# A change to a kernel

A Trainium2 kernel in Tile for eight cores. Each change is traced through the code before it is run; then its result is given, and at the end why.

## The inputs

From the reference program:

~~~python
D_MODEL = 1024
BATCH = 1
SEQ = 1024
DEPTH = 2
CTX_LEN = 256
GRID_W = 64
N_MIXERS = 2
EPS = 1e-6
N_MOD = 6
POOL_WINDOWS = (2, 4, 8, 16)
POOL_GROUPS = 4
POOL_GROUP_DIM = D_MODEL // POOL_GROUPS
MLSTM_HEADS = 8
MLSTM_V_DIM = D_MODEL // MLSTM_HEADS
MLSTM_QK_DIM = MLSTM_V_DIM // 2
MLSTM_QK_WIDTH = MLSTM_HEADS * MLSTM_QK_DIM
MLSTM_V_WIDTH = MLSTM_HEADS * MLSTM_V_DIM
MLSTM_IN_WIDTH = 2 * MLSTM_QK_WIDTH + 2 * MLSTM_V_WIDTH + 4 * MLSTM_HEADS
MLSTM_CHUNK = 64
D_FF = ((8 * D_MODEL // 3 + 255) // 256) * 256
CONV_K = 3
N_POOL_LAYERS = (DEPTH + 1) // 2
N_MLSTM_LAYERS = DEPTH // 2
kernel_name = 'hybrid_pool_mlstm_dit_block'
_drawn_inputs = setup_float32
def setup_float32(seed: int = 0) -> dict:
    key = jax.random.key(0)
    ks = jax.random.split(key, 20)
    nrm = jax.random.normal
    f32 = jnp.float32
    b_gate = jnp.concatenate([0.1 * nrm(ks[10], (N_MLSTM_LAYERS, 2 * MLSTM_HEADS), f32),
                              3.0 + 0.5 * nrm(ks[11], (N_MLSTM_LAYERS, 2 * MLSTM_HEADS), f32)], axis=-1)
    return {
        'x': nrm(ks[0], (BATCH, SEQ, D_MODEL), f32),
        'c': nrm(ks[1], (BATCH, D_MODEL), f32),
        'ctx': nrm(ks[2], (BATCH, CTX_LEN, D_MODEL), f32),
        'c_ctx': nrm(ks[3], (D_MODEL,), f32),
        'mod_w': nrm(ks[4], (DEPTH, D_MODEL, N_MOD * D_MODEL), f32) * D_MODEL ** -0.5,
        'mod_b': 0.02 * nrm(ks[5], (DEPTH, N_MOD * D_MODEL), f32),
        'norm_g': 1.0 + 0.05 * nrm(ks[6], (DEPTH, 4, D_MODEL), f32),
        'pool_w': nrm(ks[7], (N_POOL_LAYERS, POOL_GROUPS, POOL_GROUP_DIM, POOL_GROUP_DIM), f32) * POOL_GROUP_DIM ** -0.5,
        'pool_scale': 1.0 + 0.05 * nrm(ks[8], (N_POOL_LAYERS, D_MODEL), f32),
        'mlstm_w_in': nrm(ks[9], (N_MLSTM_LAYERS, D_MODEL, MLSTM_IN_WIDTH), f32) * D_MODEL ** -0.5,
        'mlstm_b_gate': b_gate,
        'mlstm_conv_w': nrm(ks[12], (N_MLSTM_LAYERS, CONV_K, CONV_K, 1, 2 * MLSTM_QK_WIDTH), f32) / CONV_K,
        'mlstm_conv_b': 0.02 * nrm(ks[13], (N_MLSTM_LAYERS, 2 * MLSTM_QK_WIDTH), f32),
        'mlstm_w_out': nrm(ks[14], (N_MLSTM_LAYERS, MLSTM_V_WIDTH, D_MODEL), f32) * MLSTM_V_WIDTH ** -0.5,
        'ffn_w_in': nrm(ks[15], (DEPTH, D_MODEL, 2 * D_FF), f32) * D_MODEL ** -0.5,
        'ffn_conv_w': nrm(ks[16], (DEPTH, CONV_K, CONV_K, 1, D_FF), f32) / CONV_K,
        'ffn_conv_b': 0.02 * nrm(ks[17], (DEPTH, D_FF), f32),
        'ffn_w_out': nrm(ks[18], (DEPTH, D_FF, D_MODEL), f32) * D_FF ** -0.5,
    }
def setup_float32(seed=0):
    import zlib
    import numpy as np
    out = dict(_drawn_inputs(seed))
    spreads = {}
    factors = {'ctx': 2.817, 'mlstm_conv_b': 5.006, 'ffn_conv_b': 5.22}
    for name, (base, spread) in spreads.items():
        noise = np.random.default_rng([zlib.crc32(name.encode()), seed]).standard_normal(out[name].shape)
        drawn = base * np.exp(spread * noise) if base else spread * noise
        out[name] = jnp.asarray(drawn.astype(out[name].dtype))
    for name, factor in factors.items():
        out[name] = (out[name] * factor).astype(out[name].dtype)
    return out
def setup_inputs():
    return {k: jnp.asarray(v).astype(jnp.bfloat16) for k, v in setup_float32(0).items()}
~~~

## The kernel

This version passes the check below. Parts that the changes do not touch are left out, as marked.

~~~python
import contextlib
import numpy as np
from concourse import mybir
import concourse.bass as bass
from concourse.replica_groups import get_cc_xor_peer_info
bf16 = mybir.dt.bfloat16
f32 = mybir.dt.float32
AF = mybir.ActivationFunctionType
ALU = mybir.AluOpType
GROUPS = [list(range(8))]
EPS = 1e-6
FW = (128, 128, 96)
FOFF = (0, 128, 256)
def input_shard_spec():
    s8 = ("core_a", "core_b", "hbm")
    return {
        "x": (None, s8, None),
        "mod_w": (None, None, s8),
        "mod_b": (None, s8),
        "ffn_conv_w": (None, None, None, None, s8),
        "ffn_conv_b": (None, s8),
    }
def _pool_matrix(n, win):
    pos = np.arange(n)
    lo = np.clip(pos - win // 2, 0, n)
    hi = np.clip(pos - win // 2 + win, 0, n)
    m = np.zeros((n, n), np.float32)
    for t in range(n):
        m[lo[t]:hi[t], t] = np.float32(1.0) / np.float32(hi[t] - lo[t])
        m[t, t] -= 1.0
    return m
# ... lines 32 to 70 left out
    trib = np.where(s[:, None] >= s[None, :], -1.0, 0.0)
    cf = np.concatenate([eye, edir, q, trif, trib], 1).astype(np.float32)
    return cb.astype(ml_dtypes.bfloat16), mc.astype(ml_dtypes.bfloat16), cf
def kernel(tc, ins, outs):
    nc = tc.nc
    with contextlib.ExitStack() as st:
        _body(tc, nc, ins, outs, st)
def _body(tc, nc, ins, outs, st):
# ... lines 79 to 82 left out
    ET = mybir.EngineType
    order = [None]
    def manual(*more):
        if order[0] is not None:
            order[0].__exit__(None, None, None)
        order[0] = tc.manual_schedule(engines={ET.PE, ET.Activation, ET.SP, *more})
        order[0].__enter__()
    st.callback(lambda: order[0].__exit__(None, None, None))
    manual()
    def T(shape, dt, name, tag=None):
        return pool.tile(shape, dt, name=name, tag=tag or name)
    def W(shape, dt, name):
        return (work1 if name in ("th", "zz", "sq", "yg", "rsl") else work).tile(shape, dt, name=name, tag=name)
    def PS(name="ps"):
        return psum.tile([128, 512], f32, name=name, tag="bank")
    def after(dma, inst):
        tc.add_manual_dep(
            dma.ins, inst.ins.name,
            mybir.DependencyInfo(mybir.DependencyClass.Sync, mybir.DependencyReason.DATA),
            reason="prefetch order")
    def coll(out, in_, stream=None, **kw):
        with tc.collective(replica_groups=GROUPS, shared_outs=[out], sems=1, stream=stream) as cc:
            (sem,) = cc.sems
            n = cc.remote_dma_broadcast_einops(out, in_, remote_sem=sem, **kw)
            cc.wait_inc(sem, n, acquire=[out])
    def coll_pieces(outs_, ins_, stream, **kw):
        with tc.collective(replica_groups=GROUPS, shared_outs=outs_, sems=len(outs_), stream=stream) as cc:
            n = [cc.remote_dma_broadcast_einops(o, i, remote_sem=sem, **kw)
                 for o, i, sem in zip(outs_, ins_, cc.sems)]
            for o, k, sem in zip(outs_, n, cc.sems):
                cc.wait_inc(sem, k, acquire=[o])
    mm = nc.tensor.matmul
    def warm(n):
        p = PS()
        for i in range(n):
            mm(p[:], lhsT=cb[:, 0:128], rhs=cb[:, 128:640], start=True, stop=True)
    act = nc.scalar.activation
    V = nc.vector
# ... lines 121 to 124 left out
    def table(name):
        nc.scalar.preload_act_table_set(name)
    EXPLN, SILU, EXPTANH = "natural_log_exp_and_others", "silu_and_others", "exp_and_others"
    RSQRT = "abs_reciprocal_sqrt_and_small"
# ... lines 129 to 133 left out
    modw = [T([128, 8, 768], bf16, "modw0", "modw"), None]
# ... lines 135 to 163 left out
    identb = cb[:, 0:128]
# ... lines 165 to 168 left out
    identf = cf[:, 0:128]
# ... lines 170 to 174 left out
    wvog = T([128, 8, 260], bf16, "wvog")
# ... lines 176 to 183 left out
    for g in range(4):
        nc.sync.dma_start(out=bgate[:, g:g + 1],
                          in_=ins["mlstm_b_gate"][0:1, bass.ds(pid + 8 * g, 1)].to_broadcast([128, 1]))
    def load_mlstm(gate):
        ds = [nc.sync.dma_start(out=cb[:, 640:2048], in_=cb_d[:, 640:2048]),
              nc.sync.dma_start(out=cf[:], in_=cf_d[:, :]),
              nc.sync.dma_start(out=wqk[:, :, 0:64], in_=mwi[:, :, bass.ds(pid * 64, 64)]),
              nc.sync.dma_start(out=wqk[:, :, 64:128], in_=mwi[:, :, bass.ds(pid * 64 + 512, 64)]),
              nc.sync.dma_start(out=wvog[:, :, 0:128], in_=mwi[:, :, bass.ds(pid * 128 + 1024, 128)]),
              nc.sync.dma_start(out=wvog[:, :, 132:260], in_=mwi[:, :, bass.ds(pid * 128 + 2048, 128)])]
        for g in range(4):
            nc.sync.dma_start(out=wvog[:, :, 128 + g:129 + g], in_=mwi[:, :, bass.ds(pid + (3072 + 8 * g), 1)])
        for d in ds:
            after(d, gate)
# ... lines 198 to 201 left out
    one1 = T([1, 128], f32, "one1")
# ... lines 203 to 226 left out
    def mod_vectors(l):
        p = PS()
        for i in range(6):
            for k in range(8):
                mm(p[:, 2 * i:2 * i + 2], lhsT=modw[l][:, k, 128 * i:128 * i + 128], rhs=sT[:, k, :],
                   start=(k == 0), stop=(k == 7))
        mv = W([128, 6, 2], f32, "mv")
        V.tensor_tensor(mv[:], p[:, 0:12].rearrange("p (i v) -> p i v", v=2),
                        mbc[:, 6 * l:6 * l + 6].unsqueeze(2).to_broadcast([128, 6, 2]), op=ALU.add)
        coll(mods[l][:].rearrange("p j k v -> p (j k v)").rearrange("p (r f) -> p r f", r=8),
             mv[:].rearrange("p i v -> p (i v)"), stream="mod", repeat="R p f -> S p R f")
# ... lines 238 to 242 left out
    def G(l, j):
        return ng[:, (l * 4 + j) * 8:(l * 4 + j) * 8 + 8]
# ... lines 245 to 247 left out
    def mlstm_consts():
        for tap in range(9):
            nc.gpsimd.tensor_scalar(mdiag[:, tap, :], identb, mcol[:, tap:tap + 1], None, op0=ALU.mult)
        nc.gpsimd.tensor_copy(bg[:], bgate[:])
    fdc = T([128, 3, 3, 128], bf16, "fdc0", "fdc")
    def build_ctx_diag():
        for ft in range(3):
            for dx in range(3):
                nc.gpsimd.tensor_scalar(fdc[0:FW[ft], ft, dx, 0:FW[ft]], identb[0:FW[ft], 0:FW[ft]],
                                        fcw[0:FW[ft], ft, 3 + dx:4 + dx], None, op0=ALU.mult)
    NT = 160
    XT = T([128, 8, NT], f32, "XT")
    def rms_tok(src, n, name):
        junk = W([128, 8, 160], bf16, "sq")[:].rearrange("p k t -> p (k t)")[:, 0:1024]
        ss = T([128, 1], f32, name + "ss")
        act(junk[0:n], src[:], AF.Square, accum_out=ss[0:n])
        act(ss[0:n], ss[0:n], AF.Abs_reciprocal_sqrt, scale=1.0 / 1024, bias=epst[0:n])
        return ss
# ... lines 266 to 271 left out
    DTG = ((0, 1, 2), (3, 4, 5), (6, 7))
    def yview(p, n, nt):
        return p[:, 0:n * nt].rearrange("p (k t) -> p k t", t=nt)
# ... lines 275 to 290 left out
    def gvec(name, l, j, gj, one_plus):
        t = T([128, 8, 2], f32, name)
        gb = G(l, gj).unsqueeze(2).to_broadcast([128, 8, 2])
        if one_plus:
            gs1_inst.append(V.scalar_tensor_tensor(t[:], mods[l][:, j], 1.0, gb, op0=ALU.add, op1=ALU.mult))
        else:
            V.tensor_tensor(t[:], mods[l][:, j], gb, op=ALU.mult)
        return t
# ... lines 299 to 302 left out
    w0 = (nc.sync.dma_start(out=wg[0][:], in_=fwin[0][:, :, bass.ds(pid * 352 + 2816, 352)]),
          nc.sync.dma_start(out=wu[0][:], in_=fwin[0][:, :, bass.ds(pid * 352, 352)]))
# ... lines 305 to 328 left out
    def shift(l, j):
        t = T([128, 8, 2], bf16, "shb%d%d" % (l, j))
        V.tensor_copy(t[:], mods[l][:, j])
        return t
    def ffn_bias(l, sh=None):
        sh = sh or shift(l, 3)
        p = PS()
        for h, w in enumerate((wg[l], wu[l])):
            for ft in range(3):
                for k in range(8):
                    mm(p[0:FW[ft], 2 * (3 * h + ft):2 * (3 * h + ft) + 2], lhsT=w[:, k, FOFF[ft]:FOFF[ft] + FW[ft]],
                       rhs=sh[:, k, :], start=(k == 0), stop=(k == 7))
        t = T([128, 2, 3, 2], f32, "fb%d" % l)
        pv = p[:, 0:12].rearrange("p (h f v) -> p h f v", h=2, f=3)
        def store(copy=V.tensor_copy):
            copy(t[:, :, 0:2], pv[:, :, 0:2])
            copy(t[0:96, :, 2], pv[0:96, :, 2])
        return t, store
# ... lines 347 to 358 left out
    def rstd_from(pss, nt, name):
        r = W([128, nt], bf16, name)
        act(r[:], pss[:, 0:nt], AF.Abs_reciprocal_sqrt, scale=1.0 / 1024, bias=epst[:])
        return r
    PIECES = ((0,), (1,), (2, 3), (4, 5), (6, 7))
    class Chain:
        def __init__(self, br, nt, name, s3w=None, late=False):
            self.late = late
            self.br, self.nt, self.name, self.s3w = br, nt, name, s3w
            self.yb = W([128, 8, nt], bf16, "yg")
            self.sq = W([128, 8, nt], bf16, "sq")
            self.h = T([128, 8, nt], bf16, "h" + name, "us1")
            self.p3, self.p1, self.p2 = PS(), PS(), PS()
        def evac(self, gi, yv):
            dts = DTG[gi]
            n, s = len(dts), slice(dts[0], dts[-1] + 1)
            act(self.sq[:, s, :], yv[:, 0:n, :], AF.Square)
            if gi == 1 and self.late:
                self.yv1 = yv
                return
            if gi == 2 and self.late:
                self.copy(1, self.yv1)
            self.copy(gi, yv)
        def copy(self, gi, yv):
            dts, xgg = DTG[gi], self.br[3]
            n, s = len(dts), slice(dts[0], dts[-1] + 1)
            (V.tensor_copy if gi == 1 and not self.late else nc.scalar.copy)(self.yb[:, s, :], yv[:, 0:n, :])
            V.tensor_tensor(xgg[:, s, :], self.yb[:, s, :], xgg[:, s, :], op=ALU.mult)
            if gi == 0 or (gi == 1 and not self.late):
                self.scale(gi)
        def scale(self, gi):
            dts, ggs = DTG[gi], self.br[1]
            n, s = len(dts), slice(dts[0], dts[-1] + 1)
            for t0, t1, v in ((0, 128, 0), (128, self.nt, 1)):
                if t1 > t0:
                    V.tensor_tensor(self.h[:, s, t0:t1], self.yb[:, s, t0:t1],
                                    ggs[:, s, v:v + 1].to_broadcast([128, n, t1 - t0]), op=ALU.mult)
        def sums(self, gi):
            nt = self.nt
            for dt in DTG[gi]:
                w = onesb[:] if self.s3w is None else self.s3w[:, dt:dt + 1].to_broadcast([128, 128])
                mm(self.p3[:, 0:nt], lhsT=w, rhs=self.sq[:, dt, :], start=(dt == 0), stop=(dt == 7))
        def products(self, gi):
            gg, ggs, ggq, xgg, xgs = self.br
            nt = self.nt
            for dt in DTG[gi]:
                for t0, t1, v in ((0, 128, 0), (128, nt, 1)):
                    if t1 > t0:
                        mm(self.p2[:, t0:t1], lhsT=ggq[:, dt, v:v + 1].to_broadcast([128, 128]),
                           rhs=self.sq[:, dt, t0:t1], start=(dt == 0 and v == 0), stop=(dt == 7 and t1 == nt))
        def cross(self, gi):
            for dt in DTG[gi]:
                mm(self.p1[:, 0:self.nt], lhsT=onesb[:], rhs=self.br[3][:, dt, :], start=(dt == 0), stop=(dt == 7))
        def finish(self, fill):
# ... lines 413 to 427 left out
            def wide(r):
                return r[:].unsqueeze(1).to_broadcast([128, 2, nt])
# ... lines 430 to 440 left out
            hq = [pool.tile([128, 8, len(ks), nt], bf16, name="%s_%d" % (self.name, q), tag="hq%d" % q)
# ... lines 442 to 445 left out
            return [t[:, :, i, :] for t, ks in zip(hq, PIECES) for i in range(len(ks))]
        def update(self, q, add=True):
            gg, nt, yb, s = self.br[0], self.nt, self.yb, slice(2 * q, 2 * q + 2)
            for t0, t1, v in ((0, 128, 0), (128, nt, 1)):
                if t1 > t0:
                    V.tensor_tensor(yb[:, s, t0:t1], yb[:, s, t0:t1], gg[:, s, v:v + 1].to_broadcast([128, 2, t1 - t0]),
                                    op=ALU.mult)
            V.tensor_tensor(yb[:, s, :], yb[:, s, :], self.r1[:].unsqueeze(1).to_broadcast([128, 2, nt]), op=ALU.mult)
            if add:
                V.tensor_tensor(XT[:, s, 0:nt], XT[:, s, 0:nt], yb[:, s, :], op=ALU.add)
    def ffn_mid(l, hq, nt, fb, hooks):
        ctx = nt > 128
        aR = [pool.tile([128, 8, nt], bf16, name="aR%d_%d" % (l, ft), tag="aR%d" % ft) for ft in range(3)]
        aT = [pool.tile([128, 8, nt], bf16, name="aT%d_%d" % (l, ft), tag="aT%d" % ft) for ft in range(3)]
        us = [T([128, 8, nt], bf16, "us%d_%d" % (l, ft), ("cw", "us1", "h")[ft]) for ft in range(3)]
        slc = [None] * 3
        bufs = []
# ... lines 463 to 467 left out
        ACT_TAPS, DVE_TAPS = (1, 4, 7), (0, 2, 3, 5, 6, 8)
# ... lines 469 to 484 left out
        def store_g(ft, pp):
            fw = FW[ft]
            for hh in range(2):
                act(gpx[ft][0:fw, 1 + 8 * hh:9 + 8 * hh, 1:65],
                    pp[hh][0:fw, :].rearrange("p (r t) -> p r t", t=64), AF.Identity, bias=fb[0:fw, 0, ft, 0:1])
            if ctx:
                act(gpc[ft][0:fw, 1:257], pp[2][0:fw, 0:256], AF.Identity, bias=fb[0:fw, 0, ft, 1:2])
        def store_u(ft, pp):
            fw = FW[ft]
            for hh in range(2):
                act(us[ft][0:fw, 4 * hh:4 * hh + 4, 0:128], pp[hh][0:fw, :].rearrange("p (r t) -> p r t", t=128),
                    AF.Identity, bias=fb[0:fw, 1, ft, 0:1])
        def ctx_product(ft, pp):
            fw = FW[ft]
            if ctx:
                V.scalar_tensor_tensor(aT[ft][0:fw, :, 128:160], pp[2][0:fw, 0:256].rearrange("p (r t) -> p r t", t=32),
                                       fb[0:fw, 1, ft, 1:2], slc[ft][0:fw, :].rearrange("p (r t) -> p r t", t=32),
                                       op0=ALU.add, op1=ALU.mult)
        def conv_ctx(ft):
            if not ctx:
                return
            fw = FW[ft]
            pc = PS()
            for dx in range(3):
                mm(pc[0:fw, 0:256], lhsT=fdc[0:fw, ft, dx, 0:fw], rhs=gpc[ft][0:fw, dx:dx + 256],
                   start=(dx == 0), stop=(dx == 2))
            slc[ft] = T([128, 256], bf16, "slc%d" % ft)
            act(slc[ft][0:fw, :], pc[0:fw, 0:256], AF.Silu, bias=fcw[0:fw, ft, 18 + l:19 + l])
        def tap_args(ft, tap):
            fw, dy, dx = FW[ft], tap // 3, tap % 3
            return gpx[ft][0:fw, dy:dy + 16, dx:dx + 64], fcw[0:fw, ft, 9 * l + tap:9 * l + tap + 1]
        def act_taps(ft, which):
            for i in which:
                src, w = tap_args(ft, ACT_TAPS[i])
                act(pa[(3 * ft + i) % 4][0:FW[ft]], src, AF.Identity, scale=w)
        def conv_steps(ft):
            fw = FW[ft]
            a = acc[ft][0:fw]
            def prod(i):
                src, w = tap_args(ft, DVE_TAPS[i])
                V.tensor_scalar(a if i == 0 else pd[i % 3][0:fw], src, w, None, op0=ALU.mult)
            def add(p, sl=slice(0, 16)):
                V.tensor_tensor(a[:, sl], a[:, sl], p[0:fw, sl], op=ALU.add)
            prod(0)
# ... lines 529 to 540 left out
        def run(steps, n=99):
            for _ in range(n):
                next(steps, None)
        def silu(ft):
            fw = FW[ft]
            res = []
            for hh in range(2):
                sl = W([128, 512], bf16, "sl")[0:fw, :]
                act(sl.rearrange("p (r t) -> p r t", t=64), acc[ft][0:fw, 8 * hh:8 * hh + 8, :], AF.Silu,
                    bias=fcw[0:fw, ft, 18 + l:19 + l])
                res.append(sl)
            return res
        def finish(ft, sls):
            fw = FW[ft]
            for hh in range(2):
                rk = slice(4 * hh, 4 * hh + 4)
                V.tensor_tensor(aT[ft][0:fw, rk, 0:128], sls[hh].rearrange("p (r t) -> p r t", t=128),
                                us[ft][0:fw, rk, 0:128], op=ALU.mult)
            coll(aR[ft][0:fw], aT[ft][0:fw], stream="main", rearrange="R p S f -> S p R f")
# ... lines 560 to 567 left out
        c0, c1, c2 = conv_steps(0), conv_steps(1), conv_steps(2)
# ... lines 569 to 601 left out
    def load_wout(l, gate):
        w = pool.tile([128, 8, 3, 1024], bf16, name="wout%d" % l, tag="wout")
        src = ins["ffn_w_out"][l].rearrange("(r f) o -> f r o", f=352)
        for ft in range(3):
            for q in range(4):
                d = nc.sync.dma_start(out=w[0:FW[ft], 2 * q:2 * q + 2, ft, :],
                                      in_=src[FOFF[ft]:FOFF[ft] + FW[ft], 2 * q:2 * q + 2, :])
                if gate is not None:
                    after(d, gate)
        wout[l] = w
# ... lines 612 to 626 left out
        sl = slice(dts[0], dts[-1] + 1)
# ... lines 628 to 643 left out
    def fill0():
        pS = PS()
        for dt in range(8):
            mm(pS[:, 0:NT], lhsT=onesb[:], rhs=sqx[:, dt, :], start=(dt == 0), stop=(dt == 7))
        for ft in range(3):
            mm(pk[0:FW[ft], 32 * ft:32 * ft + 20], lhsT=fcr[:, FOFF[ft]:FOFF[ft] + FW[ft]], rhs=identb[0:20, 0:20],
               start=True, stop=True)
        mm(pk[:, 96:105], lhsT=mcr[:], rhs=identb[0:9, 0:9], start=True, stop=True)
        mm(pk[:, 112:113], lhsT=mcb[:], rhs=half1[:, 0:1], start=True, stop=True)
        fbs.append(ffn_bias(0, sh03))
        return pS
    hq = ch.finish(fill0)
# ... lines 656 to 667 left out
    modw[1] = T([128, 8, 768], bf16, "modw1", "modw")
    def pre0(inst):
        for i in range(2):
            d = nc.sync.dma_start(out=modw[1][:, 4 * i:4 * i + 4, :], in_=mw_d[1][:, 4 * i:4 * i + 4, :])
            after(d, inst)
        load_wout(0, inst)
        load_mlstm(inst)
# ... lines 675 to 684 left out
    def shift_products():
        for vec in range(2):
            for k in range(8):
                mm(pvb[vec][:, 0:260], lhsT=sh[:, k, vec:vec + 1].to_broadcast([128, 128]), rhs=wvog[:, k, :],
                   start=(k == 0), stop=(k == 7))
        for k in range(8):
            mm(pqb[:, 0:2], lhsT=wqk[:, k, :], rhs=sh[:, k, :], start=(k == 0), stop=(k == 7))
    hq = ch.finish(shift_products)
    vb = T([128, 2, 260], f32, "vb")
# ... lines 694 to 701 left out
    wg[1] = T([128, 8, 352], bf16, "wg1", "wg")
    def load_late(gate):
        ds = [nc.sync.dma_start(out=wg[1][:], in_=fwin[1][:, :, bass.ds(pid * 352 + 2816, 352)]),
              nc.sync.dma_start(out=wu[1][:], in_=fwin[1][:, :, bass.ds(pid * 352, 352)])]
        ds += [nc.sync.dma_start(out=mwo[:, 4 * i:4 * i + 4, :],
                                 in_=ins["mlstm_w_out"][0].rearrange("(k p) o -> p k o", p=128)[:, 4 * i:4 * i + 4, :])
               for i in range(2)]
        for d in ds:
            after(d, gate)
        load_wout(1, gate)
    GL = T([128, 256], f32, "GL")
    nc.gpsimd.memset(GL[:], 0.0)
    GLb = T([128, 2, 256], bf16, "GLb")
    trib = T([128, 2, 2, 128], bf16, "trib", "xt")
    for d in range(2):
        for w in range(2):
            nc.gpsimd.tensor_copy(trib[:, d, w, :], tri[d])
    qs = T([128, 2, 1024], bf16, "qs")
    v1 = T([128, 10, 129], bf16, "v1", "cw")
    cmx = T([42, 128], f32, "cmx")
    nc.gpsimd.memset(cmx[:], 0.0)
    ends = T([42, 2], f32, "ends")
    nc.gpsimd.memset(ends[:], 0.0)
    nrl = T([42, 1], f32, "nrl")
    nc.gpsimd.memset(nrl[:], 0.0)
    at = T([128, 128], bf16, "at")
    nc.gpsimd.memset(at[:], 0.0)
    nrb = T([128, 2, 128], bf16, "nrb")
    nc.gpsimd.memset(nrb[:], 0.0)
    mrow = T([1, 64], f32, "mrow")
    nc.gpsimd.memset(mrow[:], 0.0)
    so = T([128, 8, 128], f32, "so", "aR0")
    hctx = T([128, 8, 8, 32], bf16, "hctx", "aR1")
    warm(7)
    manual(ET.DVE)
    V.memset(qs[64:128, 0, :], 0.0)
    V.memset(qs[0:64, 1, :], 0.0)
    V.memset(v1[:, :, 128:129], 1.0)
    pqk = [PS(), PS(), PS()]
    VT = ((2, 3, 4), (5, 6, 7), (8, 9), (0, 1))
    pvt = [PS() for _ in VT]
    for ks in PIECES:
        for k in ks:
            for hh in range(2):
                mm(pqk[hh][:].rearrange("p (r t) -> p r t", t=128), lhsT=wqk[:, k, :],
                   rhs=hq[k][:, 4 * hh:4 * hh + 4, 0:128], start=(k == 0), stop=(k == 7))
            mm(pqk[2][:, 0:256].rearrange("p (r t) -> p r t", t=32), lhsT=wqk[:, k, :],
               rhs=hq[k][:, :, 128:160], start=(k == 0), stop=(k == 7))
            nc.scalar.copy(hctx[:, k], hq[k][:, :, 128:160])
        if ks[-1] % 2:
            ch.update(ks[-1] // 2)
        for p, tiles in zip(pvt, VT):
            for j, i in enumerate(tiles):
                for k in ks:
                    lh = hctx[:, k, 4 * i:4 * i + 4, :].rearrange("p r t -> p (r t)") if i < 2 else hq[k][:, i - 2, 0:128]
                    ginst = mm(p[:, 132 * j:132 * j + 132], lhsT=lh, rhs=wvog[:, k, 0:132],
                               start=(k == 0 and j == 0), stop=(k == 7 and j == len(tiles) - 1))
    load_late(ginst)
    V.tensor_tensor(vb[:, :, 128:132], vb[:, :, 128:132], bg[:].unsqueeze(1).to_broadcast([128, 2, 4]), op=ALU.add)
    gg2 = gvec("gg2_1", 1, 5, 3, False)
    ggs = T([128, 2, 8], bf16, "ggs")
    V.tensor_copy(ggs[:, 0, :], gg2[:, :, 0])
    V.tensor_tensor(ggs[:, 1, :], gg2[:, :, 0], ggs[:, 0, :], op=ALU.subtract)
    NX = 128
    br = branch("_m", gg1, gs2, NX, ("fdc", "aT1"), (range(8),))
    mgx, mgc = gpx[0], gpc[0]
    act(mgc[:, 1:257], pqk[2][:, 0:256], AF.Identity, bias=qb[:, 1:2])
    for hh in range(2):
        act(mgx[:, 1 + 8 * hh:9 + 8 * hh, 1:65], pqk[hh][:].rearrange("p (r t) -> p r t", t=64), AF.Identity,
            bias=qb[:, 0:1])
    def vview(b):
        n = len(VT[b])
        return n, pvt[b][:, 0:132 * n].rearrange("p (j f) -> p j f", f=132), vb[:, 1 if b == 3 else 0]
    gcol = T([128, 10, 4], f32, "gcol")
    for b, tiles in enumerate(VT):
        n, pv, bias = vview(b)
        V.tensor_tensor(gcol[:, tiles[0]:tiles[-1] + 1, :], pv[:, :, 128:132],
                        bias[:, 128:132].unsqueeze(1).to_broadcast([128, n, 4]), op=ALU.add)
    gp = gcol[:].rearrange("p i (w d) -> p w d i", w=2)
    lfr = T([128, 2, 10], f32, "lfr")
# ... lines 782 to 785 left out
    V.scalar_tensor_tensor(lsa[:], lfr[:], -1.0, lfr[:], op0=ALU.mult, op1=ALU.max)
    act(lsa[:], lsa[:], AF.Exp, scale=-1.0)
    act(lsa[:], lsa[:], AF.Ln, bias=1.0)
    table(EXPTANH)
    V.tensor_copy(GL[:, 0:10], gp[:, 0, 0, :])
    V.tensor_copy(GL[:, 32:34], gp[:, 0, 1, 1::-1])
    V.tensor_copy(GL[:, 34:42], gp[:, 0, 1, 9:1:-1])
    V.scalar_tensor_tensor(GL[:, 64:256].rearrange("p (d x) -> p d x", x=96)[:, :, 0:10], lfr[:], 0.0, lsa[:],
                           op0=ALU.min, op1=ALU.subtract)
    V.tensor_copy(GLb[:, 0, :], GL[:])
    V.tensor_tensor(GLb[:, 1, :], GL[:], GLb[:, 0, :], op=ALU.subtract)
    for b, tiles in enumerate(VT):
        n, pv, bias = vview(b)
        V.tensor_tensor(v1[:, tiles[0]:tiles[-1] + 1, 0:128], pv[:, :, 0:128],
                        bias[:, 0:128].unsqueeze(1).to_broadcast([128, n, 128]), op=ALU.add)
    def token_proj(tiles, col, dest, bias):
        p = PS()
        n = len(tiles)
        pv = p[:, 0:128 * n].rearrange("p (c f) -> p c f", c=n)
        for c, i in enumerate(tiles):
            for k in range(8):
                if i < 2:
                    lh = hctx[:, k, 4 * i:4 * i + 4, :].rearrange("p r t -> p (r t)")
                else:
                    lh = hq[k][:, i - 2, 0:128]
                mm(pv[:, c, :], lhsT=lh, rhs=wvog[:, k, col:col + 128], start=(k == 0), stop=(k == 7))
        return lambda: V.tensor_tensor(dest, pv, bias.to_broadcast([128, n, 128]), op=ALU.add)
    def o_proj(tiles):
        return token_proj(tiles, 132, so[:, tiles[0] - 2:tiles[-1] - 1, :], vb[:, 0:1, 132:260])
    qk = T([128, 1280], bf16, "qk", "aT2")
    def conv_qk(out, n, taps, src, mid=None):
        p = PS()
        for j, tap in enumerate(taps):
            if mid is not None and j == 4:
                mid()
            o, s = src(p, tap)
            mm(o, lhsT=mdiag[:, tap, :], rhs=s, start=(j == 0), stop=False)
        mm(p[:, 0:n], lhsT=mcb[:], rhs=half1[:, 0:n], start=False, stop=True)
        th = W([128, 512], f32, "th")
        act(th[:, 0:n], p[:, 0:n], AF.Tanh)
        return lambda: V.scalar_tensor_tensor(out, th[:, 0:n], 1.0, p[:, 0:n], op0=ALU.add, op1=ALU.mult)
    def conv_x(hh, mid=None):
        return conv_qk(qk[:, 256 + 512 * hh:768 + 512 * hh], 512, range(9), lambda p, tap: (
            p[:].rearrange("p (r t) -> p r t", t=64),
            mgx[:, 8 * hh + tap // 3:8 * hh + tap // 3 + 8, tap % 3:tap % 3 + 64]), mid)
    thc = conv_qk(qk[:, 0:256], 256, (3, 4, 5), lambda p, tap: (p[:, 0:256], mgc[:, tap - 3:tap + 253]))
    pA = PS()
    for d in range(2):
        for part in range(2):
            mm(pA[0:42, 0:256], lhsT=GLb[:, part, 64 + 64 * d:106 + 64 * d], rhs=trib[:, d].rearrange("p w t -> p (w t)"),
               start=(d == 0 and part == 0), stop=False)
    for part in range(2):
        mm(pA[0:42, 0:128], lhsT=GLb[:, part, 0:42], rhs=identb, start=False, stop=(part == 1))
    F, B = slice(0, 10), slice(32, 42)
    u = T([42, 128], f32, "u")
    V.tensor_copy(u[:], pA[0:42, 0:128])
    V.tensor_tensor_scan(out=cmx[F, :], data0=u[F, :], data1=u[F, :], initial=-3e38, op0=ALU.max, op1=ALU.max)
    V.tensor_tensor_scan(out=cmx[B, ::-1], data0=u[B, ::-1], data1=u[B, ::-1], initial=-3e38, op0=ALU.max, op1=ALU.max)
    for sl, col in ((F, 127), (B, 0)):
        V.tensor_copy(ends[sl, 0:1], pA[sl, 128 + col:129 + col])
        V.tensor_copy(ends[sl, 1:2], cmx[sl, col:col + 1])
    thc()
    thl = conv_x(0)
    pB = PS()
    for w in range(2):
        mm(pB[0:1, 64 * w:64 * w + 42], lhsT=ends[:, w:w + 1], rhs=identf[0:42, 0:42], start=True, stop=True)
    crow = T([1, 42], f32, "crow")
    V.tensor_copy(crow[:], pB[0:1, 64:106])
    for d in range(2):
        V.tensor_tensor_scan(out=mrow[:, 32 * d + 1:32 * d + 11], data0=crow[:, 32 * d:32 * d + 10],
                             data1=pB[0:1, 32 * d:32 * d + 10], initial=0.0, op0=ALU.max, op1=ALU.subtract)
    thl()
    pC = PS()
    thh = conv_x(1, lambda: mm(pC[0:42, 0:1], lhsT=mrow[:, 0:42], rhs=one1[:, 0:1], start=True, stop=True))
    mp = T([42, 1], f32, "mp")
    V.tensor_copy(mp[:], pC[0:42, 0:1])
    nr = T([42, 128], f32, "nr")
    V.tensor_scalar(nr[:], cmx[:], mp[:], -1.0, op0=ALU.max, op1=ALU.mult)
    V.tensor_copy(nrl[F], nr[F, 127:128])
    V.tensor_copy(nrl[B], nr[B, 0:1])
    emt = T([42, 128], f32, "emt")
    V.tensor_tensor(emt[:], nr[:], pA[0:42, 128:256], op=ALU.add)
    wend = T([42, 128], f32, "wend")
    act(wend[:], u[:], AF.Exp, bias=nrl[:])
    act(emt[:], emt[:], AF.Exp)
    acol = T([42, 1], f32, "acol")
    act(acol[:], nrl[:], AF.Exp, bias=mp[:])
    act(at[0:42, :], nr[:], AF.Exp, bias=mp[:])
    aq = T([42, 10], f32, "aq")
    thh()
    V.tensor_scalar(aq[:], Qsel[0:42, :], acol[:], None, op0=ALU.mult)
    kq = T([128, 1024], bf16, "kq")
    kw = T([128, 2, 10, 64], bf16, "kw")
    def kq_half(hh):
        p = PS()
        mm(p[:], lhsT=swap, rhs=qk[:, 256 + 512 * hh:768 + 512 * hh], start=True, stop=True)
        nc.scalar.copy(kq[:, 512 * hh:512 * hh + 512], p[:])
    def k_turn(lo, hi):
        p = PS()
        for i in range(lo, hi):
            mm(p[:, 64 * (i - lo):64 * (i - lo) + 64], lhsT=qk[64:128, 128 * i:128 * i + 128], rhs=swap[64:128, 0:64],
               start=True, stop=True)
        def weigh(a, b):
            for d in range(2):
                top = 64 + (43 if a > 1 else 33) - a
                wv = tcol[:, 64 + a:64 + b] if d == 0 else tcol[:, top:top - (b - a):-1]
                V.tensor_tensor(kw[:, d, a:b, :], p[:, 64 * (a - lo):64 * (b - lo)].rearrange("p (i k) -> p i k", k=64),
                                wv.unsqueeze(2).to_broadcast([128, b - a, 64]), op=ALU.mult)
        return weigh
    wlo = k_turn(0, 6)
    kq_half(0)
    pD = PS()
    for w, t in enumerate((u, wend, emt)):
        mm(pD[:, 64 * w:64 * w + 42], lhsT=t[:], rhs=identf[0:42, 0:42], start=True, stop=True)
    mm(pD[:, 192:202], lhsT=edir[0:42, :], rhs=aq[:], start=True, stop=True)
    whi = k_turn(6, 10)
    kq_half(1)
    tcol = T([128, 202], f32, "tcol")
    V.tensor_copy(tcol[:, 64:106], pD[:, 64:106])
    wlo(0, 2)
    wlo(2, 6)
    whi(6, 10)
    V.tensor_copy(tcol[:, 192:202], pD[:, 192:202])
    V.tensor_copy(tcol[:, 0:42], pD[:, 0:42])
    V.tensor_copy(tcol[:, 128:170], pD[:, 128:170])
    ast = tcol[:, 192:202]
    V.tensor_copy(nrb[0:42, 0, :], nr[:])
    V.tensor_tensor(nrb[0:42, 1, :], nr[:], nrb[0:42, 0, :], op=ALU.subtract)
    def row(d, c):
        return 2 + c if d == 0 else 41 - c
    dw = T([128, 2, 8, 128], bf16, "dw", "aR2")
    sw = T([128, 2, 8, 128], bf16, "sw", "aT0")
    def dweights(hh, d):
        p = PS()
        mm(p[:].rearrange("p (c t) -> p c t", c=4), lhsT=identb, rhs=masks[d].unsqueeze(1).to_broadcast([128, 4, 128]),
           start=True, stop=False)
        for c4 in range(4):
            rw = row(d, 4 * hh + c4)
            for part in range(2):
                mm(p[:, 128 * c4:128 * c4 + 128], lhsT=identb[:, rw:rw + 1].to_broadcast([128, 128]), rhs=nrb[:, part, :],
                   start=False, stop=(c4 == 3 and part == 1))
        for c4 in range(4):
            c = 4 * hh + c4
            act(dw[:, d, c, :], p[:, 128 * c4:128 * c4 + 128], AF.Exp, bias=tcol[:, row(d, c):row(d, c) + 1])
    def scores(hh):
        p = PS()
        for c4 in range(4):
            c = 4 * hh + c4
            mm(p[:, 128 * c4:128 * c4 + 128], lhsT=kq[0:64, 128 * c:128 * c + 128],
               rhs=qk[0:64, 256 + 128 * c:384 + 128 * c], start=True, stop=True)
        def weigh():
            for d in range(2):
                V.tensor_tensor(sw[:, d, 4 * hh:4 * hh + 4, :], dw[:, d, 4 * hh:4 * hh + 4, :],
                                p[:].rearrange("p (c t) -> p c t", t=128), op=ALU.mult)
        return weigh
    seqb = [1, 0, 9, 8, 7, 6, 5, 4, 3, 2]
    def qscaled(hh):
        p = PS()
        for c in range(4):
            mm(p[:, 128 * c:128 * c + 128], lhsT=E2[:, 128 * (4 * hh + c):128 * (4 * hh + c) + 128], rhs=at[:],
               start=True, stop=True)
        sl = slice(512 * hh, 512 * hh + 512)
        nc.scalar.copy(atb[:, sl], p[:])
        nc.gpsimd.tensor_tensor(qs[0:64, 0, sl], atb[0:64, sl], qk[0:64, 256 + 512 * hh:768 + 512 * hh], op=ALU.mult)
        nc.gpsimd.tensor_tensor(qs[64:128, 1, sl], atb[64:128, sl], kq[64:128, sl], op=ALU.mult)
    Cb = T([128, 8, 129], bf16, "Cb")
    atb = T([128, 1024], bf16, "atb", "us1")
    qscaled(0)
    pst = [PS() for _ in range(3)]
    for j in range(9):
        o = pst[j // 3][:, 129 * (j % 3):129 * (j % 3) + 129]
        mm(o[0:64], lhsT=kw[:, 0, j, :], rhs=v1[:, j, :], start=True, stop=True)
        lastg = mm(o[64:128], lhsT=kw[:, 1, seqb[j], :], rhs=v1[:, seqb[j], :], start=True, stop=True)
    qscaled(1)
    w0 = scores(0)
    dweights(0, 0)
    dweights(0, 1)
    Call = T([128, 8, 129], f32, "Call", "poolw")
    V.tensor_copy(Call[:, 0, :], pst[0][:, 0:129])
    for j in range(1, 9):
        V.scalar_tensor_tensor(Call[:, j % 8, :], Call[:, j - 1, :], ast[:, j:j + 1],
                               pst[j // 3][:, 129 * (j % 3):129 * (j % 3) + 129], op0=ALU.mult, op1=ALU.add)
    nc.scalar.copy(Cb[:, 0:3, :], Call[:, 1:4, :])
    nc.scalar.copy(Cb[:, 3:7, :], Call[:, 4:8, :])
    nc.scalar.copy(Cb[:, 7, :], Call[:, 0, :])
    hsT = T([128, 8, 128], bf16, "hsT", "h")
    hsA = T([128, 8, 128], bf16, "hsA", "kw")
    def outputs(cs):
        res = []
        for c in cs:
            p = PS()
            for d in range(2):
                o = p[:, 129 * d:129 * d + 129]
                mm(o, lhsT=sw[:, d, c, :], rhs=v1[:, 2 + c, :], start=True, stop=False)
                jj = c if d == 0 else 7 - c
                mm(o, lhsT=qs[:, d, 128 * c:128 * c + 128], rhs=Cb[:, jj, :], start=False, stop=True)
            res.append(p)
        return res
    def normalise(cs, ps):
        den = W([128, 4, 2], f32, "den")
        for i in range(4):
            act(den[:, i, :], ps[i][:, 128:258:129], AF.Abs)
        t0 = W([128, 4, 128], f32, "t0")
        for i in range(4):
            nc.scalar.copy(t0[:, i, :], ps[i][:, 0:128])
        return den, t0
    def gate(cs):
        s = slice(cs[0], cs[0] + 4)
        act(so[:, s, :], so[:, s, :], AF.Tanh, scale=0.5)
        nc.gpsimd.tensor_scalar(so[:, s, :], so[:, s, :], 0.5, 0.5, op0=ALU.mult, op1=ALU.add)
    def combine(cs, ps, den, t0):
        for i, c in enumerate(cs):
            V.tensor_tensor(den[:, i, :], den[:, i, :], tcol[:, 130 + c:170 - c:39 - 2 * c], op=ALU.max)
        rec = W([128, 4, 2], f32, "rec")
        V.reciprocal(rec[:], den[:])
        V.tensor_tensor(rec[:, :, 1], rec[:, :, 1], den[:, :, 0], op=ALU.mult)
        hs = hsA[:, cs[0]:cs[0] + 4, :]
        for i in range(4):
            V.scalar_tensor_tensor(t0[:, i, :], ps[i][:, 129:257], rec[:, i, 1:2], t0[:, i, :],
                                   op0=ALU.mult, op1=ALU.add)
        for i, c in enumerate(cs):
            V.scalar_tensor_tensor(hs[:, i, :], t0[:, i, :], rec[:, i, 0:1], so[:, c, :], op0=ALU.mult, op1=ALU.mult)
        return hs
    def turn(cs, hs):
        for h in range(2):
            p2 = PS()
            for i in range(2):
                mm(p2[:, 128 * i:128 * i + 128], lhsT=hs[:, 2 * h + i, :], rhs=identb, start=True, stop=True)
            c0 = cs[2 * h]
            nc.scalar.copy(hsT[:, c0:c0 + 2, :], p2[:, 0:256].rearrange("p (c t) -> p c t", t=128))
    lo, hi = (0, 1, 2, 3), (4, 5, 6, 7)
    olo = o_proj((2, 3, 4, 5))
    w0()
    olo()
    plo = outputs(lo)
    nlo = normalise(lo, plo)
    gate(lo)
    dweights(1, 0)
    dweights(1, 1)
    w1 = scores(1)
    hlo = combine(lo, plo, *nlo)
    ohi = o_proj((6, 7, 8, 9))
    w1()
    ohi()
    pxt = [PS(), PS()]
    def xt_turn(a, b):
        for dt in range(a, b):
            mm(pxt[dt // 4][:, 128 * (dt % 4):128 * (dt % 4) + 128], lhsT=XT[:, dt, 0:128], rhs=identf,
               start=(dt % 4 == 0), stop=False)
    xt_turn(0, 2)
    phi = outputs(hi)
    nhi = normalise(hi, phi)
    gate(hi)
    turn(lo, hlo)
    fb, fb_store = ffn_bias(1)
    xt_turn(2, 6)
    hhi = combine(hi, phi, *nhi)
    fb_store()
    turn(hi, hhi)
    pg = [PS(), PS()]
    for hh in range(2):
        for i in range(4):
            for part in range(2):
                mm(pg[hh][:, 128 * i:128 * i + 128], lhsT=ggs[:, part, 4 * hh + i:4 * hh + i + 1].to_broadcast([128, 128]),
                   rhs=identb, start=(part == 0), stop=(part == 1))
    ggb = T([128, 1024], f32, "ggb", "kq")
    for hh in range(2):
# ... lines 1053 to 1058 left out
    ch = Chain(br, NX, "hq2")
    for gi, dts in enumerate(DTG):
        p = PS()
        v = yview(p, 3, NX)
        for i, dt in enumerate(dts):
            for R in range(8):
                mm(v[:, i, :], lhsT=mwo[:, R, dt * 128:dt * 128 + 128], rhs=hsR[:, R, :], start=(R == 0), stop=(R == 7))
        ch.evac(gi, v)
    hq = ch.finish(lambda: warm(4))
    table(SILU)
    for q in range(4):
        ch.update(q, add=False)
    xtok = T([128, 1024], f32, "xtok", "kw")
    def turn_y(inst):
        for dt in range(8):
            mm(pxt[dt // 4][:, 128 * (dt % 4):128 * (dt % 4) + 128], lhsT=ch.yb[:, dt, :], rhs=identb,
               start=False, stop=(dt % 4 == 3))
    def store_x():
        for hh in range(2):
            nc.scalar.copy(xtok[:, 512 * hh:512 * hh + 512], pxt[hh][:])
# ... lines 1079 to 1083 left out
    COLS = ((0, 512), (512, 256), (768, 256))
# ... lines 1085 to 1087 left out
        for p, (c0, n) in zip(pd, COLS):
# ... lines 1089 to 1094 left out
    for i, (p, (c0, n)) in enumerate(zip(pd, COLS)):
# ... lines 1096 to 1104 left out
        sl = slice(256 * q, 256 * q + 256)
# ... lines 1106 to 1122 left out
    for hh in range(2):
# ... lines 1124 to 1127 left out
~~~

## The check

Each version is built for the chip and then run in the instruction-level simulator with its race detector on. The run must end, and the outputs must be finite and agree with the reference within bounds. A version can fail by a data race, a semaphore race, a deadlock, NaN or inf, wrong values, a read of memory that it has not written, or a refusal by the build. The simulator fills memory that was never written with NaN and refuses most reads of bytes that still belong to an earlier tile. Tile gives a tile its slot at its first write; tiles of one tag take their slots in the order in which the code first writes them, while other ready work may be reordered; a deadlock over slots is found when the kernel is built. The race detector takes semaphore waits and drains, with what follows from them, as order. Queue order serves between TensorE's matmuls and transposes, except in the row-tile case below; on another engine it does not order a compute instruction's write after an earlier compute instruction's read, whatever the distance. It also counts as data races, when nothing orders them, two engines on one PSUM bank and 32-partition quadrant, reads included; two matmuls from different row tiles of one tiling mode into one bank and quadrant; and two Pool instructions in which different Q7 cores both read or both write the same 16 partitions, the cores being counted from each operand's start partition. A wait on an engine's compute instruction covers its earlier compute instructions. Most reads of SBUF or PSUM bytes last written under another tensor's name are refused, padding included.

## Change 1, to the kernel above

~~~diff
--- before.py
+++ after.py
@@ -726,7 +726,7 @@
     nc.gpsimd.memset(nrl[:], 0.0)
     at = T([128, 128], bf16, "at")
     nc.gpsimd.memset(at[:], 0.0)
-    nrb = T([128, 2, 128], bf16, "nrb")
+    nrb = T([128, 4, 128], bf16, "nrb")
     nc.gpsimd.memset(nrb[:], 0.0)
     mrow = T([1, 64], f32, "mrow")
     nc.gpsimd.memset(mrow[:], 0.0)
@@ -794,29 +794,33 @@
                            op0=ALU.min, op1=ALU.subtract)
     V.tensor_copy(GLb[:, 0, :], GL[:])
     V.tensor_tensor(GLb[:, 1, :], GL[:], GLb[:, 0, :], op=ALU.subtract)
-    for b, tiles in enumerate(VT):
+    def store_v(b):
         n, pv, bias = vview(b)
+        tiles = VT[b]
         V.tensor_tensor(v1[:, tiles[0]:tiles[-1] + 1, 0:128], pv[:, :, 0:128],
                         bias[:, 0:128].unsqueeze(1).to_broadcast([128, n, 128]), op=ALU.add)
-    def token_proj(tiles, col, dest, bias):
+    vbo = T([128, 128], bf16, "vbo")
+    V.tensor_copy(vbo[:], vb[:, 0, 132:260])
+    def o_proj(c0):
         p = PS()
-        n = len(tiles)
-        pv = p[:, 0:128 * n].rearrange("p (c f) -> p c f", c=n)
-        for c, i in enumerate(tiles):
-            for k in range(8):
-                if i < 2:
-                    lh = hctx[:, k, 4 * i:4 * i + 4, :].rearrange("p r t -> p (r t)")
-                else:
-                    lh = hq[k][:, i - 2, 0:128]
-                mm(pv[:, c, :], lhsT=lh, rhs=wvog[:, k, col:col + 128], start=(k == 0), stop=(k == 7))
-        return lambda: V.tensor_tensor(dest, pv, bias.to_broadcast([128, n, 128]), op=ALU.add)
-    def o_proj(tiles):
-        return token_proj(tiles, 132, so[:, tiles[0] - 2:tiles[-1] - 1, :], vb[:, 0:1, 132:260])
+        pv = p[:].rearrange("p (c f) -> p c f", c=4)
+        def part(cs, last):
+            for c in cs:
+                for k in range(8):
+                    mm(pv[:, c, :], lhsT=hq[k][:, c0 + c, 0:128], rhs=wvog[:, k, 132:260],
+                       start=(c == 0 and k == 0), stop=False)
+            if last:
+                mm(pv, lhsT=identb, rhs=vbo[:].unsqueeze(1).to_broadcast([128, 4, 128]), start=False, stop=True)
+        def gate():
+            sl = slice(c0, c0 + 4)
+            act(so[:, sl, :], pv, AF.Tanh, scale=0.5)
+            nc.gpsimd.tensor_scalar(so[:, sl, :], so[:, sl, :], 0.5, 0.5, op0=ALU.mult, op1=ALU.add)
+        return part, gate
     qk = T([128, 1280], bf16, "qk", "aT2")
-    def conv_qk(out, n, taps, src, mid=None):
+    def conv_qk(out, n, taps, src, mid=None, at=4):
         p = PS()
         for j, tap in enumerate(taps):
-            if mid is not None and j == 4:
+            if mid is not None and j == at:
                 mid()
             o, s = src(p, tap)
             mm(o, lhsT=mdiag[:, tap, :], rhs=s, start=(j == 0), stop=False)
@@ -824,18 +828,22 @@
         th = W([128, 512], f32, "th")
         act(th[:, 0:n], p[:, 0:n], AF.Tanh)
         return lambda: V.scalar_tensor_tensor(out, th[:, 0:n], 1.0, p[:, 0:n], op0=ALU.add, op1=ALU.mult)
-    def conv_x(hh, mid=None):
+    def conv_x(hh, mid, at):
         return conv_qk(qk[:, 256 + 512 * hh:768 + 512 * hh], 512, range(9), lambda p, tap: (
             p[:].rearrange("p (r t) -> p r t", t=64),
-            mgx[:, 8 * hh + tap // 3:8 * hh + tap // 3 + 8, tap % 3:tap % 3 + 64]), mid)
+            mgx[:, 8 * hh + tap // 3:8 * hh + tap // 3 + 8, tap % 3:tap % 3 + 64]), mid, at)
     thc = conv_qk(qk[:, 0:256], 256, (3, 4, 5), lambda p, tap: (p[:, 0:256], mgc[:, tap - 3:tap + 253]))
-    pA = PS()
-    for d in range(2):
+    pA, pB, pC = PS(), PS(), PS()
+    def decay_sums():
+        for d in range(2):
+            for part in range(2):
+                mm(pA[0:42, 0:256], lhsT=GLb[:, part, 64 + 64 * d:106 + 64 * d],
+                   rhs=trib[:, d].rearrange("p w t -> p (w t)"), start=(d == 0 and part == 0), stop=False)
         for part in range(2):
-            mm(pA[0:42, 0:256], lhsT=GLb[:, part, 64 + 64 * d:106 + 64 * d], rhs=trib[:, d].rearrange("p w t -> p (w t)"),
-               start=(d == 0 and part == 0), stop=False)
-    for part in range(2):
-        mm(pA[0:42, 0:128], lhsT=GLb[:, part, 0:42], rhs=identb, start=False, stop=(part == 1))
+            mm(pA[0:42, 0:128], lhsT=GLb[:, part, 0:42], rhs=identb, start=False, stop=(part == 1))
+    thl = conv_x(0, decay_sums, 6)
+    store_v(0)
+    store_v(1)
     F, B = slice(0, 10), slice(32, 42)
     u = T([42, 128], f32, "u")
     V.tensor_copy(u[:], pA[0:42, 0:128])
@@ -844,19 +852,20 @@
     for sl, col in ((F, 127), (B, 0)):
         V.tensor_copy(ends[sl, 0:1], pA[sl, 128 + col:129 + col])
         V.tensor_copy(ends[sl, 1:2], cmx[sl, col:col + 1])
+    def turn_ends():
+        for w in range(2):
+            mm(pB[0:1, 64 * w:64 * w + 42], lhsT=ends[:, w:w + 1], rhs=identf[0:42, 0:42], start=True, stop=True)
+    thh = conv_x(1, turn_ends, 6)
+    thl()
     thc()
-    thl = conv_x(0)
-    pB = PS()
-    for w in range(2):
-        mm(pB[0:1, 64 * w:64 * w + 42], lhsT=ends[:, w:w + 1], rhs=identf[0:42, 0:42], start=True, stop=True)
     crow = T([1, 42], f32, "crow")
     V.tensor_copy(crow[:], pB[0:1, 64:106])
     for d in range(2):
         V.tensor_tensor_scan(out=mrow[:, 32 * d + 1:32 * d + 11], data0=crow[:, 32 * d:32 * d + 10],
                              data1=pB[0:1, 32 * d:32 * d + 10], initial=0.0, op0=ALU.max, op1=ALU.subtract)
-    thl()
-    pC = PS()
-    thh = conv_x(1, lambda: mm(pC[0:42, 0:1], lhsT=mrow[:, 0:42], rhs=one1[:, 0:1], start=True, stop=True))
+    mm(pC[0:42, 0:1], lhsT=mrow[:, 0:42], rhs=one1[:, 0:1], start=True, stop=True)
+    store_v(2)
+    store_v(3)
     mp = T([42, 1], f32, "mp")
     V.tensor_copy(mp[:], pC[0:42, 0:1])
     nr = T([42, 128], f32, "nr")
@@ -874,6 +883,9 @@
     aq = T([42, 10], f32, "aq")
     thh()
     V.tensor_scalar(aq[:], Qsel[0:42, :], acol[:], None, op0=ALU.mult)
+    for i, t in enumerate((nr, u)):
+        V.tensor_copy(nrb[0:42, 2 * i, :], t[:])
+        V.tensor_tensor(nrb[0:42, 2 * i + 1, :], t[:], nrb[0:42, 2 * i, :], op=ALU.subtract)
     kq = T([128, 1024], bf16, "kq")
     kw = T([128, 2, 10, 64], bf16, "kw")
     def kq_half(hh):
@@ -892,8 +904,10 @@
                 V.tensor_tensor(kw[:, d, a:b, :], p[:, 64 * (a - lo):64 * (b - lo)].rearrange("p (i k) -> p i k", k=64),
                                 wv.unsqueeze(2).to_broadcast([128, b - a, 64]), op=ALU.mult)
         return weigh
+    olo, glo = o_proj(0)
     wlo = k_turn(0, 6)
     kq_half(0)
+    olo((0, 1), False)
     pD = PS()
     for w, t in enumerate((u, wend, emt)):
         mm(pD[:, 64 * w:64 * w + 42], lhsT=t[:], rhs=identf[0:42, 0:42], start=True, stop=True)
@@ -905,12 +919,8 @@
     wlo(0, 2)
     wlo(2, 6)
     whi(6, 10)
-    V.tensor_copy(tcol[:, 192:202], pD[:, 192:202])
-    V.tensor_copy(tcol[:, 0:42], pD[:, 0:42])
-    V.tensor_copy(tcol[:, 128:170], pD[:, 128:170])
+    V.tensor_copy(tcol[:, 128:202], pD[:, 128:202])
     ast = tcol[:, 192:202]
-    V.tensor_copy(nrb[0:42, 0, :], nr[:])
-    V.tensor_tensor(nrb[0:42, 1, :], nr[:], nrb[0:42, 0, :], op=ALU.subtract)
     def row(d, c):
         return 2 + c if d == 0 else 41 - c
     dw = T([128, 2, 8, 128], bf16, "dw", "aR2")
@@ -923,10 +933,12 @@
             rw = row(d, 4 * hh + c4)
             for part in range(2):
                 mm(p[:, 128 * c4:128 * c4 + 128], lhsT=identb[:, rw:rw + 1].to_broadcast([128, 128]), rhs=nrb[:, part, :],
-                   start=False, stop=(c4 == 3 and part == 1))
-        for c4 in range(4):
-            c = 4 * hh + c4
-            act(dw[:, d, c, :], p[:, 128 * c4:128 * c4 + 128], AF.Exp, bias=tcol[:, row(d, c):row(d, c) + 1])
+                   start=False, stop=False)
+        sel = identb[:, row(d, 4 * hh):row(d, 4 * hh) + 4] if d == 0 else identb[:, row(d, 4 * hh):row(d, 4 * hh) - 4:-1]
+        for part in range(2):
+            mm(p[:].rearrange("p (c t) -> p c t", c=4), lhsT=nrb[:, 2 + part, :],
+               rhs=sel.unsqueeze(2).to_broadcast([128, 4, 128]), start=False, stop=(part == 1))
+        act(dw[:, d, 4 * hh:4 * hh + 4, :], p[:].rearrange("p (c t) -> p c t", c=4), AF.Exp)
     def scores(hh):
         p = PS()
         for c4 in range(4):
@@ -950,21 +962,28 @@
         nc.gpsimd.tensor_tensor(qs[64:128, 1, sl], atb[64:128, sl], kq[64:128, sl], op=ALU.mult)
     Cb = T([128, 8, 129], bf16, "Cb")
     atb = T([128, 1024], bf16, "atb", "us1")
+    dweights(0, 0)
+    dweights(0, 1)
     qscaled(0)
+    olo((2, 3), True)
+    glo()
     pst = [PS() for _ in range(3)]
     for j in range(9):
         o = pst[j // 3][:, 129 * (j % 3):129 * (j % 3) + 129]
         mm(o[0:64], lhsT=kw[:, 0, j, :], rhs=v1[:, j, :], start=True, stop=True)
-        lastg = mm(o[64:128], lhsT=kw[:, 1, seqb[j], :], rhs=v1[:, seqb[j], :], start=True, stop=True)
+        mm(o[64:128], lhsT=kw[:, 1, seqb[j], :], rhs=v1[:, seqb[j], :], start=True, stop=True)
+    w0 = scores(0)
     qscaled(1)
-    w0 = scores(0)
-    dweights(0, 0)
-    dweights(0, 1)
     Call = T([128, 8, 129], f32, "Call", "poolw")
     V.tensor_copy(Call[:, 0, :], pst[0][:, 0:129])
     for j in range(1, 9):
         V.scalar_tensor_tensor(Call[:, j % 8, :], Call[:, j - 1, :], ast[:, j:j + 1],
                                pst[j // 3][:, 129 * (j % 3):129 * (j % 3) + 129], op0=ALU.mult, op1=ALU.add)
+    dweights(1, 0)
+    dweights(1, 1)
+    w1 = scores(1)
+    ohi, ghi = o_proj(4)
+    ohi(range(4), True)
     nc.scalar.copy(Cb[:, 0:3, :], Call[:, 1:4, :])
     nc.scalar.copy(Cb[:, 3:7, :], Call[:, 4:8, :])
     nc.scalar.copy(Cb[:, 7, :], Call[:, 0, :])
@@ -989,10 +1008,6 @@
         for i in range(4):
             nc.scalar.copy(t0[:, i, :], ps[i][:, 0:128])
         return den, t0
-    def gate(cs):
-        s = slice(cs[0], cs[0] + 4)
-        act(so[:, s, :], so[:, s, :], AF.Tanh, scale=0.5)
-        nc.gpsimd.tensor_scalar(so[:, s, :], so[:, s, :], 0.5, 0.5, op0=ALU.mult, op1=ALU.add)
     def combine(cs, ps, den, t0):
         for i, c in enumerate(cs):
             V.tensor_tensor(den[:, i, :], den[:, i, :], tcol[:, 130 + c:170 - c:39 - 2 * c], op=ALU.max)
@@ -1014,28 +1029,20 @@
             c0 = cs[2 * h]
             nc.scalar.copy(hsT[:, c0:c0 + 2, :], p2[:, 0:256].rearrange("p (c t) -> p c t", t=128))
     lo, hi = (0, 1, 2, 3), (4, 5, 6, 7)
-    olo = o_proj((2, 3, 4, 5))
     w0()
-    olo()
+    w1()
     plo = outputs(lo)
     nlo = normalise(lo, plo)
-    gate(lo)
-    dweights(1, 0)
-    dweights(1, 1)
-    w1 = scores(1)
     hlo = combine(lo, plo, *nlo)
-    ohi = o_proj((6, 7, 8, 9))
-    w1()
-    ohi()
+    phi = outputs(hi)
+    nhi = normalise(hi, phi)
+    ghi()
     pxt = [PS(), PS()]
     def xt_turn(a, b):
         for dt in range(a, b):
             mm(pxt[dt // 4][:, 128 * (dt % 4):128 * (dt % 4) + 128], lhsT=XT[:, dt, 0:128], rhs=identf,
                start=(dt % 4 == 0), stop=False)
     xt_turn(0, 2)
-    phi = outputs(hi)
-    nhi = normalise(hi, phi)
-    gate(hi)
     turn(lo, hlo)
     fb, fb_store = ffn_bias(1)
     xt_turn(2, 6)
~~~

### Trace

1. Hunks in order.
- `nrb` grows to [128, 4, 128] bf16, 512 more bytes per partition.
- The `v1` loop becomes `store_v(b)`, called later. `vbo` is new. `o_proj` now yields a matmul part and a gate, with the bias added in PSUM.
- `conv_qk` gains `at`, and `conv_x` passes `mid, at`.
- `pA`, `pB`, `pC` are named early. `decay_sums` and `turn_ends` go inside the two `conv_x` calls. `thl()` and `thc()` move behind both convolutions.
- `nrb` planes 2 and 3 hold `u`. The `tcol` copies are merged into columns 128:202.
- `dweights` adds `u` by matmul and uses a single Exp. Scores, weights and gates move earlier. `lastg` and the old `gate` are removed.

2. `nrb` and `dweights`. Is any row of the larger tile unwritten? `nc.gpsimd.memset(nrb[:], 0.0)` covers all four planes, and the loop `for i, t in enumerate((nr, u))` writes rows 0:42 of planes 0..3. For d=0, hh=0, `sel` is columns 2..5. For d=1 it is `identb[:, 41:37:-1]`, and for hh=1 `identb[:, 37:33:-1]`, four columns each time. `lhsT=nrb[:, 2 + part, :]` gives out[s, c, t] = u[row(d, c), s], which is what the former bias `tcol[:, row]` added. `stop` moves to the last part. Two bf16 parts keep about 16 bits of `u`. This closes.

3. `o_proj`. Only c=0, k=0 has `start=True`, in the whole 2 KiB bank. The Trainium skill's PSUM page says that such a matmul clears the written bits of the bank, so the first k of c=1, 2, 3 overwrites and later ones add. The bias matmul with `identb` writes 512 columns with `start=False` and adds `vbo`, which `V.tensor_copy(vbo[:], vb[:, 0, 132:260])` wrote. The Tanh reads PSUM on ScalarE and the Pool step reads `so` in SBUF, so both engines are legal. `combine` reads `so` only after `glo()` or `ghi()`. Closed.

4. The parameter `at` shadows the tile `at` only inside `conv_qk`, which does not use that tile. `qscaled` still sees the outer tile. The remaining use of `lastg`, if any, would be in lines left out; none is printed.

5. PSUM banks around the convolutions: does deferring `store_v` exhaust them? `pqk` is freed by the three Identity activations. Held: pvt0..3, the `thc` bank, the `thl` bank, `pA`: 7. `store_v(0)` and `store_v(1)` free two, then the `thh` bank and `pB` bring it back to 7. `pC` comes after `pB` is read. With eight banks this closes by itself.

6. Late banks: `ohi` holds one until `ghi()`, `plo` holds four, `phi` four. The last `phi` bank needs a `plo` bank released by `combine(lo, ...)` on VectorE. That depends on `den`, `t0` and `so[lo]`, all produced earlier, and not on `phi`. No cycle there.

7. The `th` tiles. `W` sends "th" to `work1`, not `work`. Activation and, after `manual(ET.DVE)`, VectorE follow code order. Activation order is now: Tanh of `thc` (th #1), Tanh of `thl` (th #2), Tanh of `thh` (th #3). VectorE order is `store_v(0)`, `store_v(1)`, `u`, scans, `ends`, then `thl()` (reads th #2), then `thc()` (reads th #1), and later `thh()` (reads th #3).

8. How many slots does the tag "th" have? The pool lines (79 to 82) are left out. The printed evidence: `silu` keeps two "sl" tiles of `work` alive together, so `work` has at least two, and a separate pool named `work1` is used for the large single-use tiles "th", "sq", "yg". The former code consumed each "th" before the next: `thc()`, then `thl = conv_x(0)`, `thl()`, then `thh = conv_x(1, ...)`, which needs only one slot. One slot is the reading the name supports.

9. Run with one slot. Tanh of `thc` writes th #1 in the slot. Tanh of `thl` must write th #2, so it waits until th #1 is released by the STT of `thc()`. On VectorE that STT stands behind the STT of `thl()`, which reads th #2. So the Tanh of `thl` waits for `thc()`, `thc()` waits behind `thl()`, and `thl()` waits for the Tanh of `thl`. Neither engine may reorder under the manual schedule. The cycle closes and the build would find it. With two slots, th #3 would wait only for `thl()`, which does not need it, and no cycle would form.

10. The merged `tcol` copy. `pD` gets columns 0:42, 64:106, 128:170 from `mm(pD[:, 64 * w:64 * w + 42], ...)` and 192:202 from the `edir` matmul. `V.tensor_copy(tcol[:, 128:202], pD[:, 128:202])` reads 170:192, 22 columns that no matmul into `pD` writes. `start=True` clears bits, not data. The bank has served earlier tiles, so those bytes belong to one. The former pair 128:170 and 192:202 avoided them. This read would be refused in the simulator.

11. Other reads of `tcol`: `130 + c:170 - c:39 - 2 * c` picks 130+c and 169-c, both written. `ast` is 192:202, written. Columns 0:42 are no longer copied and no longer read, since `dweights` dropped its bias.

12. Moved matmuls into `pst` read `kw` and `v1`; `store_v(2)` and `store_v(3)` come before them in VectorE code order, and Tile adds the cross-engine waits. `w0()` and `w1()` read `dw` after both `dweights` pairs. Closed.

13. Weighing: two faults. The read of `pD[:, 170:192]` is certain once the kernel runs. The cycle over the "th" slot rests on `work1` having one slot, which its name and the former order support, and it would be met at build, before any read. The forecast is a deadlock over the slot of "th", with the unwritten PSUM columns as the next fault should `work1` be deeper.

Verdict before the run: it deadlocks (chance of passing: 4 in 100).

### Result

The version deadlocked.

~~~text
concourse.bass_interp.DeadlockException: Deadlock detected!
Tile th_1588 (needed by I-1589, InstActivation from kernel.py::829) is waiting for a slot of tag 'th' (without tag= or offset=, a tile's tag is its name) of pool 'wk1' (bufs=1); all of that tag's slots are held by th_1566.
Tile oq_2244 (needed by I-2245, InstMemset from kernel.py::1088) is waiting for a slot of tag 'modw' of pool 'sb' (bufs=1); all of that tag's slots are held by mwo_1328.
If the tiles on a line above must be live at the same time, raise bufs= for their tag or give some of them another tag.
Core 0, ins I-1614, InstActivation from kernel.py::829 deadlocked waiting for instruction I-1589, InstActivation from kernel.py::829 to start in instruction I-1614
Core 0, ins I-1615, InstTensorScalarPtr from kernel.py::830 deadlocked waiting for instruction I-1589, InstActivation from kernel.py::829 to complete in instruction I-1615
Core 0, ins I-1616, InstTensorScalarPtr from kernel.py::830 deadlocked waiting for instruction I-1615, InstTensorScalarPtr from kernel.py::830 to start in instruction I-1616
Core 0, ins I-1618, InstTensorCopy from kernel.py::862 deadlocked waiting for instruction I-1616, InstTensorScalarPtr from kernel.py::830 to start in instruction I-1618
Core 0, ins I-1619, InstTensorScalarPtr from kernel.py::864 deadlocked waiting for instruction I-1618, InstTensorCopy from kernel.py::862 to complete in instruction I-1619
Core 0, ins I-1620, InstTensorScalarPtr from kernel.py::864 deadlocked waiting for instruction I-1618, InstTensorCopy from kernel.py::862 to complete in instruction I-1620
Core 0, ins I-1620, InstTensorScalarPtr from kernel.py::864 deadlocked waiting for instruction I-1619, InstTensorScalarPtr from kernel.py::864 to start in instruction I-1620
Core 0, ins I-1621, InstMatmult from kernel.py::866 deadlocked waiting for instruction I-1620, InstTensorScalarPtr from kernel.py::864 to complete in instruction I-1621
[cut]
~~~

## Trying a fix

Step 9: `th_1588`, needed by Tanh I-1589 of `thl`, waits on `th_1566` of `thc`; I-1615 is `thl()`, I-1616 `thc()`, and `wk1` has bufs=1. Consume `thc()` first. Step 10's read of `pD` columns 170:192 needs its split copies back. `oq_2244` likely only follows.

~~~diff
--- before.py
+++ after.py
@@ -857,6 +857,6 @@
             mm(pB[0:1, 64 * w:64 * w + 42], lhsT=ends[:, w:w + 1], rhs=identf[0:42, 0:42], start=True, stop=True)
     thh = conv_x(1, turn_ends, 6)
+    thc()
     thl()
-    thc()
     crow = T([1, 42], f32, "crow")
     V.tensor_copy(crow[:], pB[0:1, 64:106])
@@ -920,5 +920,6 @@
     wlo(2, 6)
     whi(6, 10)
-    V.tensor_copy(tcol[:, 128:202], pD[:, 128:202])
+    V.tensor_copy(tcol[:, 192:202], pD[:, 192:202])
+    V.tensor_copy(tcol[:, 128:170], pD[:, 128:170])
     ast = tcol[:, 192:202]
     def row(d, c):
~~~

With one slot, `thc()` frees it for the Tanh of `thl`, then `thl()` frees it for the Tanh of `thh`; both follow `ends`, which needs neither. Eight PSUM banks still suffice: `store_v(0)` and `store_v(1)` free two for `pB` and `pC`. The two copies read only the 52 columns written. The remaining risk is a hidden fault in the moved late stages or in left-out lines, but none shows in the printed ones. Chance of passing: 85 in 100.

The patched version passed the check.

The run confirms that the cycle over tag `th` is gone and that nothing else fails the check; the patched version was not run on a chip. Swapping the two calls cures the fault. The Tanh of `thl` now waits for `thc()`, which stands behind `ends`; with `thc()` placed ahead of `store_v(0)` it would still wait for `thc()`, but not for `ends`. The split copies give up the change's merged copy. No run tested them alone, so their need is not proven.

## Why change 1 failed

A slot is freed once all accessors of its tile finish, here last its reader; that is Tile's rule, and `bufs=1` in the message gives the single slot. `manual(ET.DVE)` and the Activation entry in `manual` keep both engines in code order, so a reader that frees the slot must not stand behind a reader of the tag's next tile. The unmodified kernel called `thc()` before `conv_x(0)` and `thl()` before `conv_x(1)`.

On a chip. The build stops while the instructions are being ordered, so no program exists and nothing reaches a chip.

The trace in hindsight. Step 9 decided it, and its cycle is the one printed. Step 8 inferred one slot from the name `work1` and the former order while the pool lines were left out; `bufs=1` in the message settles that. Step 4 is false in one point that did not matter: `conv_x(hh, mid, at)` takes a parameter `at` too, so the tile is shadowed there as well as in `conv_qk`, but `conv_x` does not use the tile either. Recounts agree: the seven banks of step 5, and the 22 columns 170:192 of step 10 that no matmul into `pD` writes.

Step 10's second fault never showed in a run: the failing version stopped at the build, and the patched version had the copy split already. Its forecast of a refused read therefore rests on the recount and the check's rule.

To carry over. When a change moves the consumers of tiles that share a tag, count the slots of that tag and check that the consumer releasing a slot does not stand, on an engine kept in code order, behind a consumer of the tile that waits for that slot. With one slot that is the next tile of the tag; with more slots it can be the next or a later one.
